# A change to a kernel

A Trainium2 kernel in raw Bass. Each change is traced through the code before it is run; then its result is given, and at the end why.

## The inputs

From the reference program:

~~~python
D_MODEL = 1024
BATCH = 1
SEQ = 512
DEPTH = 2
D_MIX = D_MODEL
A_WIDTH = D_MIX // 2
B_WIDTH = D_MIX - A_WIDTH
A_HEADS = 4
A_HEAD_DIM = A_WIDTH // A_HEADS
CHUNK = 128
B_HEADS = 4
B_VAL_DIM = B_WIDTH // B_HEADS
B_KEY_DIM = B_VAL_DIM // 2
QK_WIDTH = B_HEADS * B_KEY_DIM
GATE_RANK = 16
GATE_NORMALIZER = 16.0
N_IN = 2 * A_WIDTH + 2 * QK_WIDTH + 2 * B_WIDTH + 2 * GATE_RANK
D_FF = 2816
CONV_WIDTH = 3
EPS = 1e-6
kernel_name = "hybrid_gmlp_gla_convffn_encoder"
_drawn_inputs = setup_inputs
def setup_inputs(seed: int = 0) -> dict:
    key = jax.random.key(seed)
    ks = jax.random.split(key, 20)
    f32 = jnp.float32
    nrm = lambda k, shape, scale: jax.random.normal(k, shape, f32) * scale
    return {
        "x": nrm(ks[0], (BATCH, SEQ, D_MODEL), 1.0),
        "g_mix": 1.0 + nrm(ks[1], (DEPTH, D_MODEL), 0.02),
        "w_in": nrm(ks[2], (DEPTH, D_MODEL, N_IN), D_MODEL ** -0.5),
        "w_s": nrm(ks[3], (DEPTH, A_HEADS, CHUNK, CHUNK), CHUNK ** -0.5),
        "b_s": 1.0 + nrm(ks[4], (DEPTH, A_HEADS, CHUNK), 0.1),
        "ln_g": 1.0 + nrm(ks[5], (DEPTH, A_HEADS, A_HEAD_DIM), 0.02),
        "ln_b": nrm(ks[6], (DEPTH, A_HEADS, A_HEAD_DIM), 0.02),
        "w_gate_f": nrm(ks[7], (DEPTH, GATE_RANK, QK_WIDTH), GATE_RANK ** -0.5),
        "b_gate_f": nrm(ks[8], (DEPTH, QK_WIDTH), 0.1),
        "w_gate_b": nrm(ks[9], (DEPTH, GATE_RANK, QK_WIDTH), GATE_RANK ** -0.5),
        "b_gate_b": nrm(ks[10], (DEPTH, QK_WIDTH), 0.1),
        "g_gla": 1.0 + nrm(ks[11], (DEPTH, B_HEADS, B_VAL_DIM), 0.02),
        "w_out": nrm(ks[12], (DEPTH, D_MIX, D_MODEL), D_MIX ** -0.5),
        "g_ffn": 1.0 + nrm(ks[13], (DEPTH, D_MODEL), 0.02),
        "w_up": nrm(ks[14], (DEPTH, D_MODEL, 2 * D_FF), D_MODEL ** -0.5),
        "conv_w": nrm(ks[15], (DEPTH, CONV_WIDTH, 2 * D_FF), CONV_WIDTH ** -0.5),
        "conv_b": nrm(ks[16], (DEPTH, 2 * D_FF), 0.02),
        "w_down": nrm(ks[17], (DEPTH, D_FF, D_MODEL), D_FF ** -0.5),
        "g_final": 1.0 + nrm(ks[18], (D_MODEL,), 0.02),
    }
def setup_inputs(seed=0):
    import zlib
    import numpy as np
    out = dict(_drawn_inputs(seed))
    spreads = {}
    factors = {'ln_g': 4.7,
     'ln_b': 4.745,
     'b_gate_f': 3.6,
     'b_gate_b': 3.343,
     'g_gla': 5.315,
     'g_ffn': 2.988,
     'conv_b': 3.093,
     'g_final': 2.906}
    for name, (base, spread) in spreads.items():
        noise = np.random.default_rng([zlib.crc32(name.encode()), seed]).standard_normal(out[name].shape)
        drawn = base * np.exp(spread * noise) if base else spread * noise
        out[name] = __import__('jax').numpy.asarray(drawn.astype(out[name].dtype))
    for name, factor in factors.items():
        out[name] = (out[name] * factor).astype(out[name].dtype)
    return out
~~~

## The kernel

This version passes the check below. Parts that the changes do not touch are left out, as marked.

~~~python
from contextlib import ExitStack
import concourse.bass as bass
from concourse import mybir
F32 = mybir.dt.float32
F32R = mybir.dt.float32r
U32 = mybir.dt.uint32
ALU = mybir.AluOpType
AXIS = mybir.AxisListType
ACT = mybir.ActivationFunctionType
P = 128
D, S, DEPTH = 1024, 512, 2
KT = D // P
CH = S // P
HEADS, DK = 4, 64
# ... lines 15 to 24 left out
S1_, A11_, A12_, S2_, A22_, S3_, S4_ = range(7)
UNITS = 7
WIDE_ORDER = (A11_, A12_, S2_, S4_, S3_, S1_, A22_)
# ... lines 28 to 39 left out
PART_QUADS = (range(0, FIRST_QUADS), range(FIRST_QUADS, FIRST_QUADS + KP), range(FIRST_QUADS + KP, QUADS))
PART_TILES = (FIRST_TILES, KT, KT)
FIRST_ORDER = (A11_, A12_, S4_, S2_, S1_, A22_, S3_)
# ... lines 43 to 60 left out
LAST_OF_FIRST = unit_of(FIRST_QUADS - 1, S4_)
# ... lines 62 to 84 left out
SIDE = (["rankT", "spread", "sum"]
        + [f"keys{c}" for c in range(4)] + [f"state{s}" for s in range(3)]
# ... lines 87 to 94 left out
X_GROUPS = ((0,), (1,), (2,), (3,), (4, 5), (6, 7))
W_PARTS = (slice(0, 2 * P), slice(2 * P, 4 * P), slice(4 * P, SLAB))
def encoder(nc, xT, slabs, rank_w, gate_w, gate_b, spatial_w, spatial_b, ln_gb, gains, gla_gain, conv, consts, outT):
    with ExitStack() as ctx:
# ... lines 99 to 119 left out
        with nc.sbuf_tensor("arena", [P, 23 * S], F32) as arena:
# ... lines 121 to 160 left out
        ident, after = (consts_sb[:, i * P:(i + 1) * P] for i in range(2))
        def slot(i, n=1):
            return arena[:, i * S:(i + n) * S]
        kT, qT = [slot(0), slot(1)], [slot(2), slot(3)]
        A = [slot(h) for h in range(4)]
        keT = [slot(4 + t) for t in range(4)]
        kend = [slot(c) for c in range(4)]
        osq = keT
# ... lines 169 to 202 left out
        y = [bank[:, :] for bank in side_banks]
# ... lines 204 to 208 left out
        def side(name):
            return side_banks[PAIRED[name] if name in PAIRED else side_at[name] % RING]
# ... lines 211 to 235 left out
        side_ready = sem("side_ready")
# ... lines 237 to 250 left out
        cum_exp_done = sem("cum_exp_done")
        end_exp_done = sem("end_exp_done")
        qk_done = sem("qk_done")
        vb_done = sem("vb_done")
        keT_done, kend_done = sem("keT_done"), sem("kend_done")
# ... lines 256 to 285 left out
        kept, va_added, g_added = sem("kept"), sem("va_added"), sem("g_added")
# ... lines 287 to 311 left out
        def load_x(eng, g):
            first, n = X_GROUPS[g][0], len(X_GROUPS[g])
            rows = xT[first * P:(first + n) * P, :].rearrange("(k p) s -> p k s", p=P)
            eng.dma_start(x[:, first * S:(first + n) * S].rearrange("p (k s) -> p k s", k=n),
# ... lines 316 to 318 left out
        def _(sp):
# ... lines 320 to 326 left out
            def load_wide(L):
# ... lines 328 to 334 left out
                low_of(L, wide(S2_, 1))
                sp.wait_ge(s4_made, 16 * L + 16)
                sp.dma_start(two(wide_raw[2]), wide_block(L, 2)).then_inc(third_loaded, 16)
                low_of(L, wide(S4_, 1))
                sp.dma_start(two(wide_raw[1]), wide_block(L, 3)).then_inc(wide_loaded, 16)
                for h, unit in enumerate((wide(S3_, 0), wide(S3_, 1), wide(A22_, 0), wide(A22_, 1))):
# ... lines 341 to 363 left out
            def load_first_part(L):
# ... lines 365 to 375 left out
                low_of(L, unit_of(0, S4_))
# ... lines 377 to 386 left out
                low_of(L, unit_of(0, S3_))
                load_a11(L, 2)
                low_of(L, unit_of(1, S2_))
# ... lines 390 to 392 left out
                low_of(L, unit_of(1, S3_))
                load_down(L, 0, 0)
                low_of(L, unit_of(1, S4_))
                load_down(L, 0, 2)
                low_of(L, unit_of(2, S2_))
# ... lines 398 to 400 left out
                low_of(L, unit_of(2, S3_))
                load_a11(L, 3)
                low_of(L, unit_of(2, S4_))
# ... lines 404 to 408 left out
            def load_next_first(L, d):
                first = PART_QUADS[d][-1] + 1
                for j, load in ((1, load_a21), (0, load_a11), (2, load_a12)):
                    low_of(L, DOWN_UNIT[d] + j)
                    load(L, first)
                    if j == 0:
                        load_s2(L, first)
            def load_quads(L, d):
                first, last = PART_QUADS[d][0], PART_QUADS[d][-1]
                for j, load in ((1, load_a21), (0, load_a11), (2, load_a12)):
                    low_of(L, DOWN_UNIT[d - 1] + RING + j)
                    load(L, first + 1)
                    if j == 0:
                        load_s2(L, first + 1)
                low_of(L, DOWN_UNIT[d - 1] + RING + 3)
                load_a22(L, first)
                for q in range(first + 2, last + 1):
                    low_of(L, unit_of(q - 2, S2_))
# ... lines 427 to 429 left out
                    low_of(L, unit_of(q - 2, S3_))
                    load_a11(L, q)
                    low_of(L, unit_of(q - 2, S4_))
                    load_s2(L, q)
                    load_a12(L, q)
            def load_downs(L, d):
                last = PART_QUADS[d][-1]
                low_of(L, unit_of(last - 1, S2_))
# ... lines 438 to 440 left out
                low_of(L, unit_of(last - 1, S3_))
                load_down(L, d, 0)
                low_of(L, unit_of(last - 1, S4_))
# ... lines 444 to 446 left out
                low_of(L, unit_of(last, S3_))
                load_down(L, d, 4)
                load_down(L, d, 5)
                low_of(L, unit_of(last, S4_))
# ... lines 451 to 495 left out
            def store(half, first, n):
                w = HALVES[half]
                sp.wait_ge(final_done, half * KT + first + n)
                sp.dma_start(outT[first * P:(first + n) * P, w].rearrange("(k p) s -> p k s", p=P),
                             slot(12 + first, n).rearrange("p (k s) -> p k s", k=n)[:, :, w]
                             ).then_inc(out_stored, 16)
            stores = [(0, m, 2) for m in range(0, KT, 2)] + [(1, 0, 2), (1, 2, 2), (1, 4, 2), (1, 6, 1), (1, 7, 1)]
            for half, first, n in stores:
                store(half, first, n)
            sp.wait_ge(out_stored, 16 * len(stores))
        @block.gpsimd
        def _(pool):
# ... lines 508 to 529 left out
            def low_slabs(first, end):
                with pool.Fori(first // RING, end // RING) as q:
# ... lines 532 to 575 left out
            def low_of_wide(L, i, half):
                source = wide_raw[{A11_: 0, S3_: 0, A12_: 1, S4_: 1, A22_: 1, S2_: 2, S1_: 2}[i]]
                low(L, wide(i, half), source[:, half * SLAB:(half + 1) * SLAB])
            def mixer_lows(L):
# ... lines 580 to 595 left out
                low_of_wide(L, S2_, 0)
                low_of_wide(L, S2_, 1)
                low_of_wide(L, S4_, 0)
                low_of_wide(L, S4_, 1)
                wide_s1(L)
                for i in (S3_, S1_, A22_):
# ... lines 602 to 629 left out
            def low_of_quad(L, q, i):
                source = (raw1[PARITY[q]], raw0[PARITY[q]], raw2[PARITY[q]], s2_raw[PARITY[q]], raw(3),
                          raw0[PARITY[q]], raw2[PARITY[q]])[i]
                low(L, unit_of(q, i), raw(2) if q == 0 and i == S4_ else source)
            def low_quad(L, q, following):
# ... lines 635 to 641 left out
                low_of_quad(L, q, S2_)
# ... lines 643 to 645 left out
                low_of_quad(L, q, S3_)
                low_of_quad(L, q, S4_)
            for L in range(DEPTH):
# ... lines 649 to 665 left out
                low_of_quad(L, 0, S4_)
                low_of_quad(L, 0, S2_)
# ... lines 668 to 671 left out
                low_of_quad(L, 0, S3_)
# ... lines 673 to 688 left out
        def _(act):
# ... lines 690 to 692 left out
            def gain_hi(m, r, n=S):
                act.activation(xg_hi[:, bass.ds(m * S, n)], x[:, bass.ds(m * S, n)], ACT.Copy,
                               scale=gains_sb[:, bass.ds(r * KT + m, 1)]).then_inc(xg_hi_done, 1)
# ... lines 696 to 708 left out
            def root(name, done, count, r_ap, scale, n):
                act.wait_ge(side_ready, count)
                act.activation(r_ap, side(name)[:, 0:n], ACT.Sqrt, bias=eps[:, 0:1], scale=scale).then_inc(done, 1)
# ... lines 712 to 757 left out
            with act.Fori(0, DEPTH) as L:
# ... lines 759 to 780 left out
                def scale_first(k):
                    if k == KP - 1:
                        act.wait_ge(t_raw_done, L * 2 * KP + 1)
                    for o in range(2):
                        act.activation(m_pair_raw[k][:, o * S:(o + 1) * S], x[:, (2 * k + o) * S:(2 * k + o + 1) * S],
                                       ACT.Copy, scale=gains_sb[:, bass.ds(L * 2 * KT + 2 * k + o, 1)]
                                       ).then_inc(pair_scaled, 1)
                def first_high(k):
                    act.wait_ge(t_raw_done, L * 2 * KP + (k + 1))
                    act.activation(m_hi[:, k * 3 * H:(k + 1) * 3 * H], m_raw, ACT.Copy,
                                   scale=-1.0).then_inc(t_hi_done, 1)
# ... lines 792 to 803 left out
                for t in range(4):
                    act.wait_ge(z_ready[t % 2], L * 2 + (t // 2 + 1))
                    act.activation(softplus[t], side(f"z{t}")[:, :], ACT.Abs,
                                   bias=gate_b_sb[:, bass.ds(L * 4 + t, 1)]).then_inc(softplus_done, 1)
                    act.wait_ge(softplus_done, L * 12 + (2 * t + 1))
                    act.activation(softplus[t], softplus[t], ACT.Exp, scale=-1.0).then_inc(softplus_done, 1)
# ... lines 810 to 815 left out
                first_high(2)
                for t in range(4):
                    cum = side(f"z{t}")
                    act.wait_ge(cum_done, L * 16 + 4 * (t + 1))
                    act.activation(qd[t], cum[:, :], ACT.Exp, scale=1.0 / 16).then_inc(cum_exp_done, 1)
                    act.activation(ki[t], cum[:, :], ACT.Exp, scale=-1.0 / 16).then_inc(cum_exp_done, 1)
                    edge = P - 1 if t < 2 else 0
                    act.activation(decay[:, t * CH:(t + 1) * CH],
                                   cum[:, :].rearrange("p (c i) -> p c i", c=CH)[:, :, edge],
                                   ACT.Exp, scale=1.0 / 16).then_inc(cum_exp_done, 1)
                    act.activation(total[:, t * CH:(t + 1) * CH],
                                   cum[:, :].rearrange("p (c i) -> p c i", c=CH)[:, :, edge],
                                   ACT.Copy, scale=1.0 / 16).then_inc(total_done, 1)
                high_after_values(A11_, 1, 0, first_loaded, 1, 3)
                high_after_values(A12_, 0, 1, wide_loaded, 2, 2)
                first_high(3)
                for t in range(CH):
                    acc_at(N_VB + t + 1)
                    if t == CH - 1:
                        high_after_values(A12_, 1, 1, wide_loaded, 2, 3)
                    act.activation(vb[t], acc[t][:, :], ACT.Copy, scale=rstd[:, t:t + 1]).then_inc(vb_done, 1)
                for t in range(4):
# ... lines 838 to 844 stand in the diff
                def gelu_va(t):
                    act.wait_ge(va_added, L * 6 + (t + 1 if t < 2 else t + 3))
                    vt = va[:, t * S:(t + 1) * S]
                    act.activation(vt, vt, ACT.Gelu, scale=rstd[:, t:t + 1]).then_inc(va_gelu, 1)
                def copy_score(h):
                    act.wait_ge(scored[h % 2], L * 4 + (2 * (h // 2) + 1))
                    act.activation(A[h], side(f"score_f{h}")[:, :], ACT.Copy).then_inc(score_copied, 1)
                def gelu_u(h):
                    act.wait_ge(u_lin, L * 4 + (h + 1))
                    uh = u[:, h * S:(h + 1) * S]
                    act.activation(uh, uh, ACT.Gelu).then_inc(u_gelu, 1)
                def square_o(h):
                    act.wait_ge(o_summed, L * 4 + (h + 1))
                    act.activation(osq[h], side(f"o{h}")[:, :], ACT.Square).then_inc(osq_done, 1)
                def ln_root(half):
                    w = slice(half * 8, half * 8 + 8)
                    act.wait_ge(mv_done, L * 16 + (8 * half + 8))
                    act.activation(ln_std[:, w], mv[:, :].rearrange("p (a b) -> p a b", b=2)[:, w, 1], ACT.Sqrt,
                                   bias=eps[:, 0:1]).then_inc(ln_std_done, 1)
                def silu_g(t):
                    act.wait_ge(g_added, L * 4 + (t + 3 if t < 2 else t - 1))
                    act.activation(g[t], g[t], ACT.Silu, scale=rstd[:, t:t + 1]).then_inc(g_silu, 1)
                def high_gated(h):
                    side_wait(f"turned{h}")
                    act.activation(featT(True, h), side(f"turned{h}")[:, :], ACT.Copy,
                                   scale=gla_sb[:, bass.ds(L * HEADS + h, 1)]).then_inc(feat_hi_done, 1)
# ... lines 871 to 873 left out
                high_wide(S2_, 0, 2, third_added, 3, 2)
# ... lines 875 to 878 left out
                high_wide(S2_, 1, 2, third_added, 3, 2)
                high_wide(S4_, 0, 1, s4_made, 1, 1)
# ... lines 881 to 883 left out
                high_wide(S4_, 1, 1, s4_made, 1, 1)
                gelu_va(0)
                gelu_va(1)
                high_wide(S3_, 0, 0, s3_made, 1, 1)
# ... lines 888 to 891 left out
                high_wide(S3_, 1, 0, s3_made, 1, 1)
# ... lines 893 to 901 left out
                for t in (2, 3, 0, 1):
                    act.activation(g[t], acc[t % 2][:, :], ACT.Copy).then_inc(kept, 1)
# ... lines 904 to 912 left out
                act.activation(o_std[:, :], o_sum[:, :], ACT.Sqrt, bias=eps[:, 0:1],
                               scale=1.0 / P).then_inc(o_std_done, 1)
# ... lines 915 to 932 left out
                def scale_pair(k):
                    for o in range(2):
                        act.activation(pair_raw[:, o * S:(o + 1) * S], x[:, (2 * k + o) * S:(2 * k + o + 1) * S],
                                       ACT.Copy, scale=gains_sb[:, bass.ds((L * 2 + 1) * KT + 2 * k + o, 1)]
                                       ).then_inc(pair_scaled, 1)
                def t_high(k):
# ... lines 939 to 941 left out
                    act.activation(t_hi[:, k * 3 * H:(k + 1) * 3 * H], t_raw, ACT.Copy,
                                   scale=-1.0).then_inc(t_hi_done, 1)
                def out_gain(m):
# ... lines 945 to 949 left out
                    act.activation(y[m % 2][:, 0:n], x[:, m * S:m * S + n], ACT.Copy,
                                   scale=gains_sb[:, bass.ds((L * 2 + 1) * KT + m, 1)]).then_inc(gain_copied, 1)
# ... lines 952 to 967 left out
                def high_s2(q):
                    act.wait_ge(s2_added[PARITY[q]], loads(q))
                    high(unit_of(q, S2_), s2_raw[PARITY[q]])
# ... lines 971 to 973 left out
                def high_s3(q):
                    act.wait_ge(s3_added[PARITY[q]], loads(q))
                    high(unit_of(q, S3_), raw0[PARITY[q]])
                def high_s4(q):
                    act.wait_ge(s4_added[PARITY[q]], loads(q))
                    high(unit_of(q, S4_), raw2[PARITY[q]] if q else raw(2))
# ... lines 980 to 990 left out
                def centre(q, j):
# ... lines 992 to 994 left out
                    act.activation(z[j], y[j], ACT.Identity, scale=conv_sb[:, bass.ds(coef + 1, 1)],
# ... lines 996 to 1002 left out
                def copy(q, unit, bank, to):
                    act.wait_ge(acc_ready, L * NU + (unit_of(q, unit) + 1))
                    act.activation(to, acc[bank][:, :], ACT.Copy).then_inc(copied, 1)
                def quad_step(d, q):
                    first, last = PART_QUADS[d][0], PART_QUADS[d][-1]
                    if q > first:
                        centre(q - 1, 1)
                    high_s2(q)
                    if q > first:
# ... lines 1012 to 1014 left out
                    if q > first:
# ... lines 1016 to 1020 left out
                    if q > first:
                        silu(q - 1, 1)
                    high_s4(q)
                    if q > first:
                        feat_high(q - 1, 0)
                        act.wait_ge(c12_added, quad_at(q))
                    copy(q, S2_, 1, u2_copy)
# ... lines 1028 to 1031 left out
                    if q > first:
# ... lines 1033 to 1037 left out
                    copy(q, S3_, 1, u3_copy)
# ... lines 1039 to 1042 left out
                def second_step():
# ... lines 1044 to 1054 left out
                    copy(1, S2_, 1, u2_copy)
# ... lines 1056 to 1058 left out
                    copy(1, S3_, 1, u3_copy)
# ... lines 1060 to 1116 left out
                copy(0, S2_, 1, u2_copy)
# ... lines 1118 to 1121 left out
                copy(0, S3_, 1, p1_copy)
# ... lines 1123 to 1148 left out
            def root_half(half):
                c = slice(half * CH // 2, (half + 1) * CH // 2)
                act.wait_ge(side_ready, DEPTH * NSIDE + 2 * half + 1)
                act.activation(std[:, c], last_sum[half][:, c], ACT.Sqrt, bias=eps[:, 0:1],
                               scale=1.0 / D).then_inc(std_done, 1)
# ... lines 1154 to 1160 left out
        def _(dve):
            def gain_lo(m, r):
                w = bass.ds(m * S, S)
                dve.wait_ge(xg_hi_done, r * KT + m + 1)
                dve.scalar_tensor_tensor(out=xg_lo[:, w], in0=x[:, w], scalar=gains_sb[:, bass.ds(r * KT + m, 1)],
                                         in1=xg_hi[:, w].bitcast(F32), op0=ALU.mult,
# ... lines 1167 to 1201 left out
            with dve.Fori(0, DEPTH) as L:
# ... lines 1203 to 1210 left out
                dve.tensor_tensor(rankT[:, :], side("rankT")[:, :], rstdT[:, :],
                                  ALU.mult).then_inc(rankT_done, 1)
                with dve.If(L < DEPTH - 1):
                    rank_lo(L + 1)
                for t in range(2):
                    acc_at(N_K + t + 1)
                    dve.tensor_tensor(kT[t], acc[t][:, :], rstdT[:, :], ALU.mult).then_inc(kT_done, 1)
                def first_low(k):
                    w = slice(k * 3 * H, (k + 1) * 3 * H)
                    dve.wait_ge(t_hi_done, L * 2 * KP + (k + 1))
                    dve.scalar_tensor_tensor(out=m_lo[:, w], in0=m_raw, scalar=-1.0, in1=m_hi[:, w].bitcast(F32),
                                             op0=ALU.mult, op1=ALU.subtract).then_inc(t_ready, 1)
                for t in range(2):
                    acc_at(N_Q + t + 1)
                    dve.scalar_tensor_tensor(out=qT[t], in0=acc[2 + t][:, :], scalar=DK ** -0.5, in1=rstdT[:, :],
                                             op0=ALU.mult, op1=ALU.mult).then_inc(qT_done, 1)
                    if t == 0:
                        first_low(0)
                for t in range(4):
                    z_t = side(f"z{t}")[:, :]
                    dve.wait_ge(softplus_done, L * 12 + (2 * t + 1))
                    dve.tensor_scalar(z_t, z_t, gate_b_sb[:, bass.ds(L * 4 + t, 1)], 0.0, ALU.add,
                                      ALU.min).then_inc(negative_done, 1)
                first_low(1)
                for t in range(4):
                    dve.wait_ge(softplus_done, L * 12 + (8 + t + 1))
                    dve.wait_ge(negative_done, L * 4 + (t + 1))
                    for c in range(CH):
                        first, last = c * P, (c + 1) * P - 1
                        w = slice(first, last + 1) if t < 2 else slice(last, first - 1 if c else None, -1)
                        dve.tensor_tensor_scan(side(f"z{t}")[:, w], side(f"z{t}")[:, w], softplus[t][:, w], 0.0,
# ... lines 1242 to 1258 stand in the diff
                    vt = va[:, t * S:(t + 1) * S]
                    dve.tensor_tensor(vt, vt, acc[2 + t % 2][:, :], ALU.add).then_inc(va_added, 1)
                def add_g(t, products, bank):
                    acc_at(N_WIDE + 2 * products)
                    dve.wait_ge(kept, L * 8 + 8)
                    dve.scalar_tensor_tensor(out=g[t], in0=acc[bank][:, :], scalar=-1.0, in1=g[t],
# ... lines 1265 to 1272 stand in the diff
                                side("state0")[:, :]).then_inc(state_done, 1)
                for s in range(1, 3):
                    side_wait(f"state{s}")
                    dve.wait_ge(state_done, L * 9 + (1 + 4 * (s - 1)))
                    for dr in range(4):
                        chunk = s if dr < 2 else CH - 1 - s
                        dve.scalar_tensor_tensor(out=state[:, s, dr // 2, dr % 2, :],
                                                 in0=state[:, s - 1, dr // 2, dr % 2, :],
# ... lines 1281 to 1286 stand in the diff
                        i = t * HEADS + h
                        dve.bn_stats(bn[:, i * 6:(i + 1) * 6], va[:, i * P:(i + 1) * P]).then_inc(bn_done, 1)
                    for h in range(HEADS):
                        i = t * HEADS + h
                        dve.wait_ge(bn_done, L * 16 + (i + 1))
                        on_its_own(dve)
                        dve.bn_aggr(mv[:, i * 2:(i + 1) * 2], bn[:, i * 6:(i + 1) * 6]).then_inc(mv_done, 1)
                def scale_u(h):
                    acc_at(N_U + h + 1)
                    dve.tensor_tensor(u[:, h * S:(h + 1) * S], acc[(h + 2) % RING][:, :], rstdT[:, :],
                                      ALU.mult).then_inc(u_lin, 1)
                def select_scores(h):
                    dve.wait_ge(scored[h % 2], L * 4 + (2 * (h // 2) + 2))
                    dve.wait_ge(score_copied, L * 4 + (h + 1))
                    on_its_own(dve)
                    dve.copy_predicated(A[h].rearrange("p (c i) -> p c i", c=CH),
                                        after.bitcast(U32).unsqueeze(1).broadcast_to([P, CH, P]),
                                        side(f"score_b{h}")[:, :].rearrange("p (c i) -> p c i", c=CH)
                                        ).then_inc(score_done, 1)
                def layernorm(t):
                    for h in range(HEADS):
                        i = t * HEADS + h
                        vi = va[:, i * P:(i + 1) * P]
                        dve.tensor_scalar(vi, vi, mv[:, i * 2:i * 2 + 1], ln_rstd[:, i:i + 1],
                                          ALU.subtract, ALU.mult).then_inc(vhat_done, 1)
                    vt = va[:, t * S:(t + 1) * S]
                    dve.wait_ge(vhat_done, L * 16 + 4 * (t + 1))
                    dve.tensor_tensor(vt, vt, ln_sb[:, 0:S], ALU.mult).then_inc(vn_done, 1)
# ... lines 1315 to 1320 left out
                def scale_o(h):
                    dve.tensor_tensor(A[h].rearrange("p (c e) -> p c e", c=CH),
                                      side(f"o{h}")[:, :].rearrange("p (c e) -> p c e", c=CH),
                                      o_rstd[:, h * CH:(h + 1) * CH].unsqueeze(2).broadcast_to([P, CH, P]),
                                      ALU.mult).then_inc(o_scaled, 1)
                def add_bias(h):
                    side_wait(f"mix{h}")
                    dve.tensor_tensor(mt[h].rearrange("p (c i) -> p c i", c=CH),
                                      side(f"mix{h}")[:, :].rearrange("p (c i) -> p c i", c=CH),
                                      spatial_b_sb[:, h * P:(h + 1) * P].unsqueeze(1).broadcast_to([P, CH, P]),
                                      ALU.add).then_inc(mixed, 1)
                def mix_u(h):
                    dve.wait_ge(mixed, L * 4 + (h + 1))
                    dve.wait_ge(u_gelu, L * 4 + (h + 1))
                    dve.tensor_tensor(mt[h], mt[h], u[:, h * S:(h + 1) * S], ALU.mult).then_inc(u_mixed, 1)
# ... lines 1336 to 1340 left out
                def gate_o(h):
# ... lines 1342 to 1344 left out
                    dve.tensor_tensor(oh, oh, g_of[:, h, :, :], ALU.mult).then_inc(o_gated, 1)
                def low_gated(h):
                    dve.wait_ge(feat_hi_done, L * NF + (h + 1))
                    dve.scalar_tensor_tensor(out=featT(False, h), in0=side(f"turned{h}")[:, :],
                                             scalar=gla_sb[:, bass.ds(L * HEADS + h, 1)],
                                             in1=featT(True, h).bitcast(F32), op0=ALU.mult,
# ... lines 1351 to 1363 left out
                add_va(2, 4, kept, L * 8 + 2)
                add_va(3, 4, kept, L * 8 + 2)
# ... lines 1366 to 1368 left out
                add_va(2, 6, va_added, L * 6 + 2)
                add_va(3, 6, va_added, L * 6 + 2)
# ... lines 1371 to 1376 left out
                ln_scale(1)
                layernorm(2)
                dve.wait_ge(o_std_done, L + 1)
                dve.reciprocal(o_rstd[:, :], o_std[:, :]).then_inc(o_rstd_done, 1)
                dve.wait_ge(o_rstd_done, L + 1)
                for h in range(HEADS):
                    scale_o(h)
                layernorm(3)
                add_g(0, 7, 0)
                add_g(1, 7, 1)
                scale_u(0)
                gate_o(0)
                gate_o(1)
                scale_u(1)
                gate_o(2)
                gate_o(3)
                for h in range(HEADS):
                    add_bias(h)
                mix_u(0)
                mix_u(1)
                scale_u(2)
                for h in range(HEADS):
# ... lines 1399 to 1407 stand in the diff
                    dve.wait_ge(acc_ready, n + 1)
                    dve.tensor_tensor(x[:, bass.ds(m * S, S)], x[:, bass.ds(m * S, S)], acc[j][:, :],
                                      ALU.add).then_inc(x_done, 1)
                def t_low(k):
                    t1 = t1_raw[:, k * H:(k + 1) * H]
                    dve.wait_ge(t1_hi_done, (L * 2 + 1) * KP + (k + 1))
                    dve.tensor_tensor(xg12_lo[:, k, :], t1, xg12_hi[:, k, :].bitcast(F32),
                                      ALU.subtract).then_inc(t1_ready, 1)
                    w = slice(k * 3 * H, (k + 1) * 3 * H)
                    dve.wait_ge(t_hi_done, (L * 2 + 1) * KP + (k + 1))
                    dve.scalar_tensor_tensor(out=t_lo[:, w], in0=t_raw, scalar=-1.0, in1=t_hi[:, w].bitcast(F32),
                                             op0=ALU.mult, op1=ALU.subtract).then_inc(t_ready, 1)
                def feat_low(tile, k, b):
                    dve.wait_ge(feat_hi_done, L * NF + (KT + tile + 1))
                    dve.tensor_tensor(featT(False, k), gated[b], featT(True, k).bitcast(F32),
                                      ALU.subtract).then_inc(feat_ready, 1)
                def quad_at(q):
                    return L * QUADS + q
                def halves(bank):
                    return bank.rearrange("p (r s) -> p r s", r=2)
                def add_c11(q):
                    dve.wait_ge(acc_ready, L * NU + (unit_of(q, A12_) + 1))
                    dve.wait_ge(copied, (quad_at(q) * COPIES + 2))
                    dve.tensor_tensor(y_of[:, 0, :, 0, :], halves(acc[0][:, :]), halves(p1_copy),
                                      ALU.add).then_inc(c11_added, 1)
                def add_c12(q):
                    dve.wait_ge(acc_ready, L * NU + (unit_of(q, S4_) + 1))
                    dve.tensor_tensor(y_of[:, 0, :, 1, :], halves(acc[bank_of(q)[0]][:, :]), halves(u2_copy),
                                      ALU.add).then_inc(c12_added, 1)
                def add_c22(q):
                    dve.wait_ge(feat_ready, L * NF + (KT + 2 * q))
                    dve.wait_ge(copied, (quad_at(q) * COPIES + 4))
                    dve.scalar_tensor_tensor(out=y_of[:, 1, :, 1, :], in0=halves(acc[1][:, :]), scalar=-1.0,
                                             in1=halves(p5_copy), op0=ALU.mult,
                                             op1=ALU.subtract).then_inc(c22_added, 1)
                def add_c21(q):
                    dve.scalar_tensor_tensor(out=y_of[:, 1, :, 0, :], in0=halves(acc[bank_of(q)[1]][:, :]), scalar=-1.0,
                                             in1=halves(u3_copy), op0=ALU.mult,
                                             op1=ALU.subtract).then_inc(c21_added, 1)
                def first_c11():
# ... lines 1448 to 1450 left out
                    dve.tensor_tensor(y_of[:, 0, :, 0, :], halves(acc[0][:, :]), halves(u3_copy),
                                      ALU.add).then_inc(c11_added, 1)
                def first_rest():
                    c12 = y_of[:, 0, :, 1, :]
                    dve.wait_ge(copied, quad_at(0) * COPIES + 3)
                    dve.tensor_tensor(c12, halves(acc[2][:, :]), halves(u2_copy), ALU.add).then_inc(first_c12, 1)
                    dve.wait_ge(first_c12, L + 1)
                    dve.tensor_tensor(c12, c12, halves(p5_copy), ALU.add).then_inc(c12_added, 1)
                    scale(0, 0)
                    scale(0, 2)
                    dve.wait_ge(copied, quad_at(0) * COPIES + 4)
                    for t, bank, copy, added in ((1, 1, p5_copy, c22_added), (0, 0, p1_copy, c21_added)):
                        dve.scalar_tensor_tensor(out=y_of[:, 1, :, t, :], in0=halves(acc[bank][:, :]), scalar=-1.0,
                                                 in1=halves(copy), op0=ALU.mult, op1=ALU.subtract).then_inc(added, 1)
                    scale(0, 1)
                def scale(q, j):
                    for added in ((c21_added, c22_added) if j % 2 else (c11_added, c12_added)):
                        dve.wait_ge(added, quad_at(q) + 1)
                    dve.tensor_tensor(y[j], y[j], rstdT[:, :], ALU.mult).then_inc(scaled[j], 1)
                def taps(q, j):
                    coef = ((L * FT + (2 * q + j // 2)) * 2 + j % 2) * 4
                    dve.wait_ge(centred[j], quad_at(q) + 1)
                    for tap, to, of in ((0, z[j][:, 1:S], y[j][:, 0:S - 1]),
                                        (2, z[j][:, 0:S - 1], y[j][:, 1:S])):
                        dve.scalar_tensor_tensor(out=to, in0=of,
                                                 scalar=conv_sb[:, bass.ds(coef + tap, 1)], in1=to,
                                                 op0=ALU.mult, op1=ALU.add).then_inc(tapped[j], 1)
                        dve.wait_ge(tapped[j], quad_at(q) * 2 + (tap // 2 + 1))
                def gate(q, b):
                    dve.wait_ge(silu_made[b], quad_at(q) + 1)
                    dve.tensor_tensor(gated[b], silu_of[b], z[2 * b + 1], ALU.mult).then_inc(gate_made[b], 1)
                def quad_low(q, b):
                    feat_low(2 * q + b, feat_of(q) + b, b)
                def convolve(q):
                    add_c12(q)
                    scale(q, 0)
                    taps(q, 1)
                    scale(q, 2)
                    taps(q, 0)
                    scale(q, 3)
# ... lines 1491 to 1496 left out
                def first_convolve():
                    taps(0, 0)
                    taps(0, 1)
                    scale(0, 3)
# ... lines 1501 to 1506 left out
                def convolve_last(q):
                    add_c12(q)
                    scale(q, 0)
                    taps(q, 1)
                    taps(q, 0)
                    scale(q, 2)
                    gate(q, 0)
                    scale(q, 3)
# ... lines 1515 to 1519 left out
                def quad_step(d, q):
# ... lines 1521 to 1527 left out
                    scale(q, 1)
# ... lines 1529 to 1602 left out
            def diagonal(half):
# ... lines 1604 to 1607 left out
                dve.tensor_tensor(diag[:, HALVES[half]].rearrange("p (c i) -> p c i", c=CH // 2),
                                  ident.unsqueeze(1).broadcast_to([P, CH // 2, P]),
                                  rstd[:, c].unsqueeze(2).broadcast_to([P, CH // 2, P]),
                                  ALU.mult).then_inc(diag_done, 1)
            def finish(half, m):
# ... lines 1613 to 1615 left out
                dve.scalar_tensor_tensor(out=xg_out(m)[:, w], in0=x[:, m * S:(m + 1) * S][:, w],
                                         scalar=gains_sb[:, col:col + 1], in1=last_spread[half],
                                         op0=ALU.mult, op1=ALU.mult).then_inc(final_done, 1)
# ... lines 1619 to 1633 left out
        def _(pe):
            def three(out, w_pair, a_pair, first, last):
                (wh, wl), (ah, al) = w_pair, a_pair
                pe.matmul(out, wh, ah, start=first, stop=False)
# ... lines 1638 to 1664 left out
            def token_sums(name, r):
                pe.wait_ge(ssq_added, (r + 1) * KT)
                for c in range(CH):
                    last = pe.matmul(side(name)[:, c:c + 1], ssq[:, c * P:(c + 1) * P], ones[:, 0:1],
# ... lines 1669 to 1673 left out
            def spread(name, d):
                pe.matmul(side(name)[:, :], ones[:, :], d, start=True, stop=True).then_inc(side_ready, 1)
# ... lines 1676 to 1678 left out
            for L in range(DEPTH):
# ... lines 1680 to 1714 left out
                for k in range(KT):
                    for part in range(2):
                        last = pe.matmul(side("rankT")[:, :], rank_split[:, k * P:(k + 1) * P],
# ... lines 1718 to 1724 left out
                pe.wait_ge(rankT_done, L + 1)
                pe.wait_ge(par_loaded, L * 64 + 64)
                for t in range(4):
                    a = (t % 2) * DK
                    pe.matmul(side(f"z{t}")[:, :], gate_sb[a:a + DK, t * P:(t + 1) * P], rankT[a:a + DK, :],
                              start=True, stop=True).then_inc(z_ready[t % 2], 1)
                slab_wait(3)
                project(3, xg)
                def values():
                    for n, s in enumerate(VALUE_ORDER):
                        slab_wait(N_VB + s)
                        for kk in range(2):
                            k = 2 * s + kk
                            first, last_k = n == 0 and kk == 0, n == RING - 1 and kk == 1
                            for t in range(CH):
                                if first:
                                    pe.wait_ge(*((kT_done, L * 2 + (t + 1)) if t < 2 else (qT_done, L * 2 + (t - 1))))
                                (wh, wl), (ah, al) = w_block(s, kk * S, S), xg(k, t * P, P)
                                pe.matmul(acc[t][:, :], ah, wh, start=first, stop=False)
                                pe.matmul(acc[t][:, :], al, wh, start=False, stop=False)
                                last = pe.matmul(acc[t][:, :], ah, wl, start=False, stop=last_k)
                                if last_k:
# ... lines 1747 to 1754 stand in the diff
                            for t in range(2):
                                ah, al = stationary(k, t)
                                out = acc[bank + t][:, :]
                                pe.matmul(out, ah, wh, start=(first and k == 0), stop=False, skip_group_check=True)
                                pe.matmul(out, al, wh, start=False, stop=False, skip_group_check=True)
                                last = pe.matmul(out, ah, wl, start=False, stop=(k == KP - 1), skip_group_check=True)
                        last.then_inc(acc_ready, 1)
                def plain(odd, at):
                    return lambda k, t: xg(2 * k + odd, at * H + t * P, P)
                def combined(i):
                    def stationary(k, t):
                        a = k * 3 * H + (i - 2) * H + t * P
                        return m_hi[:, a:a + P], m_lo[:, a:a + P]
                    return stationary
                def combined_first(k, t):
                    a = k * H + t * P
                    return m1_hi[:, a:a + P], m1_lo[:, a:a + P]
                def keys():
                    pe.wait_ge(keT_done, L * 4 + 4)
                    for c in range(CH):
                        for t in range(4):
                            last = pe.transpose(side(f"keys{c}")[:, t * P:(t + 1) * P],
                                                keT[t][:, c * P:(c + 1) * P], ident)
                        last.then_inc(side_ready, 1)
                def states():
                    for s in range(3):
                        pe.wait_ge(kend_done, L * 4 + 4)
                        for d, c in ((0, s), (1, CH - 1 - s)):
                            for h in range(HEADS):
                                a = (h % 2) * DK
                                last = pe.matmul(side(f"state{s}")[a:a + DK, (2 * d + h // 2) * P:(2 * d + h // 2 + 1) * P],
# ... lines 1786 to 1788 left out
                def score_pair(pair):
# ... lines 1790 to 1793 left out
                    for c in range(CH):
                        early, late = slice(c * P, c * P + DK), slice(c * P + DK, (c + 1) * P)
                        every = slice(c * P, (c + 1) * P)
                        for d, keys, queries in ((0, early, every), (1, late, every), (0, late, late), (1, early, early)):
                            rows = slice(0, DK) if keys == early else slice(DK, P)
                            for h in heads:
                                a = (h % 2) * DK
                                last = pe.matmul(side(f"score_{'fb'[d]}{h}")[rows, queries],
                                                 ki[2 * d + pair][a:a + DK, keys],
# ... lines 1803 to 1810 left out
                def o_pair(pair):
                    heads = (2 * pair, 2 * pair + 1)
                    for h in heads:
# ... lines 1814 to 1816 left out
                        for c in range(CH):
                            w = slice(c * P, (c + 1) * P)
                            pe.matmul(side(f"o{h}")[:, w], A[h][:, w], vb[c][:, h * P:(h + 1) * P],
                                      start=(c == 0), stop=False)
                    for n, (c, d, s) in enumerate(carried):
                        w = slice(c * P, (c + 1) * P)
                        for h in heads:
                            a = (h % 2) * DK
                            last = pe.matmul(side(f"o{h}")[:, w], qd[2 * d + pair][a:a + DK, w],
                                             state[a:a + DK, s, d, pair, :], start=False, stop=(n == len(carried) - 1))
                            if n == len(carried) - 1:
                                last.then_inc(o_summed, 1)
                carried = ([(c, 0, c - 1) for c in range(1, CH)] + [(c, 1, 2 - c) for c in range(CH - 1)])
                def mix(h):
                    for c in range(CH):
                        last = pe.matmul(side(f"mix{h}")[:, c * P:(c + 1) * P], va[:, (c * 4 + h) * P:(c * 4 + h + 1) * P],
                                         spatial_sb[:, h * P:(h + 1) * P], start=True, stop=True)
                    last.then_inc(side_ready, 1)
                def turn(h):
                    for c in range(CH):
                        w = slice(c * P, (c + 1) * P)
                        last = pe.transpose(side(f"turned{h}")[:, w], A[h][:, w], ident)
                    last.then_inc(side_ready, 1)
                values()
                pe.wait_ge(vb_done, L * 4 + 2)
                wide_product(0, A11_, plain(0, 0), True)
                pe.wait_ge(vb_done, L * 4 + 4)
                wide_product(2, A12_, plain(1, 0), True)
# ... lines 1845 to 1852 stand in the diff
                wide_product(2, S4_, plain(1, 1), True)
                score_pair(1)
                pe.wait_ge(kept, L * 8 + 4)
                wide_product(0, S3_, combined(3), False)
                pe.wait_ge(va_added, L * 6 + 4)
                pe.wait_ge(t1_ready, L * 2 * KP + KP)
                wide_product(2, S1_, combined_first, True)
                o_pair(0)
                o_pair(1)
                pe.wait_ge(kept, L * 8 + 8)
                wide_product(0, A22_, combined(4), True)
                bank_read = [(g_added, L * 4 + (h + 1)) for h in range(HEADS)]
                for h in range(HEADS):
                    slab_wait(N_U + h)
                    pe.wait_ge(*bank_read[h])
                    project((h + 2) % RING, xg, unit=N_U + h)
                    if h == 1:
                        pe.wait_ge(vn_done, L * 8 + 8)
                        for i in range(HEADS):
                            pe.wait_ge(o_scaled, L * 4 + (i + 1))
                            mix(i)
                    elif h == 2:
                        for i in range(HEADS):
                            pe.wait_ge(o_gated, L * 4 + (i + 1))
                            pe.wait_ge(mixed, L * 4 + (i + 1))
                            turn(i)
                for q in range(KT // RING):
                    for j in (1, 2, 3):
                        pe.wait_ge(lo_done, L * NU + q * RING + (N_OUT + j + 1 + RING))
# ... lines 1882 to 1887 left out
                def product(bank, unit, moving, first, pairs=range(KP), ready=None):
                    slab_wait(unit)
                    for k in pairs:
                        if ready is not None:
                            pe.wait_ge(*ready(k))
                        for r in range(2):
                            wh, wl = weights(unit, r * (SLAB // 2) + k * P, P)
                            xh, xl = moving(k)
                            out = acc[bank][:, r * H:(r + 1) * H]
                            pe.matmul(out, wh, xh, start=(first and k == 0 and r == 0), stop=False,
# ... lines 1898 to 1912 left out
                def first_products():
# ... lines 1914 to 1928 left out
                    product(2, unit_of(0, S4_), b22, True)
                    pe.wait_ge(copied, L * QUADS * COPIES + 1)
                    product(1, unit_of(0, S2_), t2, False, early, t_pair)
# ... lines 1932 to 1934 left out
                    product(1, unit_of(0, S2_), t2, False, late, t_pair)
# ... lines 1936 to 1938 left out
                    product(1, unit_of(0, S3_), t3, False)
                def up_products(d, q):
                    quads = L * QUADS + q
                    own, other = bank_of(q)
                    def free(added, bank):
                        if q == PART_QUADS[d][0]:
                            pe.wait_ge(x_done, L * NX + RING + d * KT + RING + bank + 1)
# ... lines 1946 to 1956 left out
                    product(1, unit_of(q, S2_), t2, False)
# ... lines 1958 to 1960 left out
                    product(1, unit_of(q, S3_), t3, False)
                    product(own, unit_of(q, S4_), b22, False)
# ... lines 1963 to 2027 left out
def kernel(x, g_mix, w_in, w_s, b_s, ln_g, ln_b, w_gate_f, b_gate_f, w_gate_b, b_gate_b,
# ... lines 2029 to 2053 left out
    R = G + B_W
    every = range(0, D)
    slabs = []
    for l in range(DEPTH):
# ... lines 2058 to 2063 left out
        for first in range(FIRST_TILES - KT, FT, KT):
            tiles = range(max(first, 0), first + KT)
# ... lines 2066 to 2099 left out
~~~

## The check

Each version is built for the chip and then run in the instruction-level simulator with its race detector on. The run must end, and the outputs must be finite and agree with the reference within bounds. A version can fail by a data race, a semaphore race, a deadlock, NaN or inf, wrong values, a read of memory that it has not written, or a refusal by the build. The simulator fills memory that was never written with NaN and refuses most reads of bytes that still belong to an earlier tile. The race detector takes semaphore waits and drains, with what follows from them, as order. Queue order serves between TensorE's matmuls and transposes, except in the row-tile case below; on another engine it does not order a compute instruction's write after an earlier compute instruction's read, whatever the distance. It also counts as data races, when nothing orders them, two engines on one PSUM bank and 32-partition quadrant, reads included; two matmuls from different row tiles of one tiling mode into one bank and quadrant; and two Pool instructions in which different Q7 cores both read or both write the same 16 partitions, the cores being counted from each operand's start partition. A wait on an engine's compute instruction covers its earlier compute instructions. Most reads of SBUF or PSUM bytes last written under another tensor's name are refused, padding included.

## Change 1, to the kernel above

~~~diff
--- before.py
+++ after.py
@@ -838,7 +838,7 @@
                     act.wait_ge(total_done, L * 4 + (t + 1))
                     for c in range(CH):
                         w = slice(c * P, (c + 1) * P)
-                        act.activation(keT[t][:, w], side(f"z{t}")[:, w], ACT.Exp, scale=-1.0 / 16,
+                        act.activation(side(f"z{t}")[:, w], side(f"z{t}")[:, w], ACT.Exp, scale=-1.0 / 16,
                                        bias=total[:, t * CH + c:t * CH + c + 1]).then_inc(end_exp_done, 1)
                 def keep(t):
                     act.activation(va[:, t * S:(t + 1) * S], acc[t % 2][:, :], ACT.Copy).then_inc(kept, 1)
@@ -1242,17 +1242,20 @@
                                                ALU.add, ALU.subtract).then_inc(cum_done, 1)
                 first_low(2)
                 dve.wait_ge(qT_done, L * 2 + 2)
-                for t in range(4):
+                def decay_queries_and_keys(t):
                     dve.wait_ge(cum_exp_done, L * 12 + (3 * t + 2))
                     dve.tensor_tensor(qd[t], qd[t], qT[t % 2], ALU.mult).then_inc(qk_done, 1)
                     dve.tensor_tensor(ki[t], ki[t], kT[t % 2], ALU.mult).then_inc(qk_done, 1)
+                for t in range(3):
+                    decay_queries_and_keys(t)
                 first_low(3)
                 for t in range(4):
                     dve.wait_ge(end_exp_done, L * 16 + 4 * (t + 1))
-                    dve.tensor_tensor(keT[t], keT[t], kT[t % 2], ALU.mult).then_inc(keT_done, 1)
+                    dve.tensor_tensor(keT[t], side(f"z{t}")[:, :], kT[t % 2], ALU.mult).then_inc(keT_done, 1)
                 for c in range(CH):
                     side_wait(f"keys{c}")
                     dve.tensor_copy(kend[c], side(f"keys{c}")[:, :]).then_inc(kend_done, 1)
+                decay_queries_and_keys(3)
                 def add_va(t, products, before, n):
                     acc_at(N_WIDE + 2 * products)
                     dve.wait_ge(before, n + (t % 2 + 1))
@@ -1265,8 +1268,6 @@
                                              op0=ALU.mult, op1=ALU.subtract).then_inc(g_added, 1)
                 dve.wait_ge(t1_hi_done, L * 2 * KP + KP)
                 dve.tensor_tensor(m1_lo[:, :], m1_raw, m1_hi[:, :].bitcast(F32), ALU.subtract).then_inc(t1_ready, KP)
-                add_va(0, 2, kept, L * 8)
-                add_va(1, 2, kept, L * 8)
                 side_wait("state0")
                 dve.wait_ge(cum_exp_done, L * 12 + 12)
                 dve.tensor_copy(state[:, 0, :, :, :].rearrange("p d r e -> p (d r e)"),
@@ -1281,6 +1282,8 @@
                                                  scalar=decay[:, dr * CH + chunk:dr * CH + chunk + 1],
                                                  in1=side(f"state{s}")[:, dr * P:(dr + 1) * P],
                                                  op0=ALU.mult, op1=ALU.add).then_inc(state_done, 1)
+                add_va(0, 2, kept, L * 8)
+                add_va(1, 2, kept, L * 8)
                 def norm_sums(t):
                     dve.wait_ge(va_gelu, L * 4 + (t + 1))
                     for h in range(HEADS):
@@ -1399,9 +1402,9 @@
                     low_gated(h)
                 low_mixed(0)
                 low_mixed(1)
+                scale_u(3)
                 mix_u(2)
                 low_mixed(2)
-                scale_u(3)
                 mix_u(3)
                 low_mixed(3)
                 def add_to_x(n, m, j):
@@ -1747,8 +1750,8 @@
                                     last.then_inc(acc_ready, counted(N_VB + RING - 1) if t == CH - 1 else 1)
                         if n < RING - 1:
                             last.then_inc(group_used, 1)
-                def wide_product(bank, i, stationary, first):
-                    for half in range(2):
+                def wide_product(bank, i, stationary, first, halves=(0, 1)):
+                    for half in halves:
                         slab_wait(wide(i, half))
                         for k in (2 * half, 2 * half + 1):
                             wh, wl = weights(wide(i, half), (k % 2) * S, S)
@@ -1845,8 +1848,9 @@
                 keys()
                 pe.wait_ge(t_ready, L * 2 * KP + KP)
                 pe.wait_ge(kept, L * 8 + 2)
-                wide_product(0, S2_, combined(2), False)
+                wide_product(0, S2_, combined(2), False, (0,))
                 states()
+                wide_product(0, S2_, combined(2), False, (1,))
                 pe.wait_ge(qk_done, L * 8 + 8)
                 score_pair(0)
                 pe.wait_ge(va_added, L * 6 + 2)
~~~

### Trace

**Step 1. The diff, hunk by hunk.**
- ACT: the end exponential writes `side(f"z{t}")[:, w]` (PSUM) in place instead of `keT[t][:, w]`. It still increments `end_exp_done`.
- DVE: the query/key loop becomes `decay_queries_and_keys(t)`, called for t = 0..2 before `first_low(3)` and for t = 3 after the four `kend` copies. `keT[t]` now reads `side(f"z{t}")` as in0. Semaphores touched: `qk_done`, `keT_done`, `kend_done`.
- DVE: `add_va(0..1)` moves from before `side_wait("state0")` to after the state recurrence. It increments `va_added`.
- DVE: `scale_u(3)` moves ahead of `mix_u(2)`. It reads acc bank (3+2)%4 = 1 and increments `u_lin`.
- PE: `wide_product` gains `halves`. The S2_ product on banks 0 and 1 is split around `states()`.

**Step 2. In-place exponential on ACT.** ACT's earlier reads of the same bank are the `qd`, `ki`, `decay` and `total` activations, of which `total` comes last. Could the new write overtake those reads? The line `act.wait_ge(total_done, L * 4 + (t + 1))` waits on the last of the four for this t, and a wait on an engine's compute instruction covers its earlier compute instructions. The DVE scans that wrote the bank come before `act.wait_ge(cum_done, L * 16 + 4 * (t + 1))`. The four chunks write disjoint columns. Output and input are fp32 in PSUM, and the Trainium skill's PSUM page lets ScalarE read PSUM and write 4-byte dtypes there. This write is ordered.

**Step 3. DVE reading the z bank.** For t = 0, L = 0, `dve.wait_ge(end_exp_done, 4)` matches four chunk increments. For t = 3 the count is 16, which again matches. The `tensor_tensor` has one PSUM input and one SBUF input, which is legal. Can `keys0` overwrite a z bank before that read? `pe.wait_ge(keT_done, L * 4 + 4)` stands before every transpose, and the four `keT` products are the z banks' last readers. That closes the bank reuse.

The `keT` slots 4..7 are now first written by DVE after `end_exp_done`, so ACT's earlier work is covered. Some other earlier users of those slots are in left-out lines.

**Step 4. Where the moved t = 3 call reads.** The call performs:
- `dve.tensor_tensor(qd[t], qd[t], qT[t % 2], ALU.mult)` with `qT[1]`;
- `dve.tensor_tensor(ki[t], ki[t], kT[t % 2], ALU.mult)` with `kT[1]`.

The layout line is `kT, qT = [slot(0), slot(1)], [slot(2), slot(3)]`, so `kT[1]` is slot 1 and `qT[1]` is slot 3. Further down stands `kend = [slot(c) for c in range(4)]`. So `kend[1]` is slot 1 and `kend[3]` is slot 3: the same bytes of `arena`, columns 512..1023 and 1536..2047.

DVE order at L = 0 after the change:
- calls t = 0, 1, 2 bring `qk_done` to 6;
- `first_low(3)`;
- four `keT` products bring `keT_done` to 4;
- `kend[0]`, `kend[1]`, `kend[2]`, `kend[3]` are copied from the key banks, bringing `kend_done` to 4;
- call t = 3 reads slot 3, then slot 1.

In the earlier order all four calls came before the copies. The chain `keT_done` → PE transposes → `side_wait(f"keys{c}")` then ordered those reads ahead of the overwrite. The t = 3 reads now fall outside that chain.

**Step 5. Is the read after the copy ordered?** The last write to slot 3 is `dve.tensor_copy(kend[c], ...)` with c = 3, immediately before the call. The call's only wait is `dve.wait_ge(cum_exp_done, L * 12 + (3 * t + 2))`, here 11. That is an ACT semaphore, raised before ACT began the end exponentials, so it says nothing about `kend_done`. No printed DVE line waits on `kend_done`; its visible waiter is PE in `states()`.

Could DVE queue order serve? The Trainium skill's VectorE page says that the DRAIN does not make a same-engine read-after-write safe, and that AWS's compiler treats such a pair as needing a semaphore. The check takes waits and drains as order; queue order, which it grants between TensorE's matmuls and transposes except in the row-tile case, does not serve between these two DVE compute instructions. The passing code waits on its own results elsewhere too, for example `dve.wait_ge(qT_done, L * 2 + 2)` before reading `qT`. So the copy into slot 3 and the read of `qT[1]` are two conflicting accesses that nothing orders, on every schedule.

**Step 6. Values, even in program order.** With the copies complete, `qd[3]` is multiplied by `kend[3]` and `ki[3]` by `kend[1]`, that is, by transposed decayed keys instead of queries and keys. The backward scores and carried outputs of pair 1 are wrong but finite. All the bytes belong to one tensor, `arena`, so the refusal for another tensor's name does not apply. Wrong values would show only when outputs are compared, after the race.

**Step 7. Remaining hunks.**
- PE split: `last.then_inc(acc_ready, 1)` stands inside the half loop, so two increments are kept. `first` is False and `stop` falls at k = KP − 1 in the second call. The state matmuls go to side banks, so the open groups of banks 0 and 1 are untouched.
- Cycle question: `states()` needs `kend_done` 4, which comes from DVE before its state waits. The second S2_ half follows, and `add_va(0)` waits for it after the state recurrence. `score_pair(0)` needs `qk_done` 8, and the t = 3 call is issued before the state waits. The later `va_added` 2 wait precedes only later products. No cycle shows in the printed lines.
- `scale_u(3)`: it needs project 3 on PE, issued after the `turn` calls, whose `o_gated` and `mixed` come from DVE lines before `scale_u(2)` and the `low_gated` loop. It depends on neither `mix_u(2)` nor `low_mixed(2)` in the printed lines. `mix_u(3)` still waits `u_gelu`.

**Step 8. Weighing.** The in-place exponential and the PE split hold up. The moved t = 3 call reads slots 3 and 1 just after DVE rewrote them as `kend`, with no wait on `kend_done`. The race in the first layer is certain and is met before the output comparison that would show the wrong products. The expected outcome is a reported data race on `arena`, with wrong values behind it.

Verdict before the run: it fails with a data race (chance of passing: 3 in 100).

### Result

The version failed with a data race.

~~~text
RaceCondition: Single-core race (core 0)
READ(arena) without proper synchronization with prior op WRITE(arena) which is DVE instruction #63, but this READ is only synchronized with DVE instructions through #59.
Prior Instruction I-4928 : DVE TensorCopy wait:S[side_ready]>=R[DVE_tmp_4925] out=[dt.float32@arena_set+1536:[[11776, 128], [1, 512]]] in=[dt.float32@sides_set+512:[[2048, 128], [1, 512]]]  update:S[kend_done]++1
Current Instruction I-4930 : DVE TensorTensor wait:S[cum_exp_done]>=R[DVE_tmp_4853] out=[dt.float32@arena_set+5632:[[11776, 128], [1, 512]]] in=[dt.float32@arena_set+5632:[[11776, 128], [1, 512]], dt.float32@arena_set+1536:[[11776, 128], [1, 512]]] op=AluOpType.mult  update:S[qk_done]++1
~~~

## Trying a fix

Step 5 found this. The write of #63, `arena` offset 1536, is `kend[3]`; the read is `qT[1]`, synchronized only through #59, the last `keT` product. The call must precede that product, so that `keT_done`, the transposes and `side_ready` order its reads before the copies.

~~~diff
--- before.py
+++ after.py
@@ -1250,4 +1250,5 @@
                     decay_queries_and_keys(t)
                 first_low(3)
+                decay_queries_and_keys(3)
                 for t in range(4):
                     dve.wait_ge(end_exp_done, L * 16 + 4 * (t + 1))
@@ -1256,5 +1257,4 @@
                     side_wait(f"keys{c}")
                     dve.tensor_copy(kend[c], side(f"keys{c}")[:, :]).then_inc(kend_done, 1)
-                decay_queries_and_keys(3)
                 def add_va(t, products, before, n):
                     acc_at(N_WIDE + 2 * products)
~~~

The t = 3 reads now precede all `keT` products. PE's wait for four `keT_done` increments covers them, and `side_ready` carries that order to each `kend` copy. `qk_done` still reaches 8 per layer, and the call needs only ACT's earlier exponentials. The split S2_ product, moved `add_va` and early `scale_u(3)` had little or no chance to fail before; left-out aliases there remain the main risk, a modest one. Chance of passing: 88 in 100.

The patched version passed the check.

The run confirms that the earlier call cures the fault, with no wait added; the patched version was not run on a chip. It gives up deferring the call past the copies, but keeps it behind `first_low(3)`. "Must precede" is too strong: with the call between that product and the copies, a DVE wait for all of the layer's `qk_done` increments before the first copy would order its reads too. "Needs only" omits `qT` and `kT`. The other hunks passed together; none was tested alone.

## Why change 1 failed

The check's statement decides the case: waits and drains count as order, while queue order serves between TensorE's matmuls and transposes, except in the row-tile case, and not between compute instructions on DVE. Before the change, the t = 3 reads preceded the fourth `keT` product, so the wait for four `keT_done` covered them. A chip would be harmed (not run): the skill's VectorE page denies that the DRAIN makes such a read safe, and in program order the operands are already `kend`.

The trace in hindsight. The forecast of the trace was right. Steps 4 and 5 decided it and hold.

Step 7 is false in "`add_va(0)` waits for it", said of the second S2_ half. `add_va(0, 2, kept, L * 8)` asks for `N_WIDE + 2 * products`, that is 4 half-products: the two halves each of A11_ and A12_. S2_ is the third product, and the first `add_va` count that includes it is the one in `add_va(2, 4, ...)`. The body of `acc_at` is left out, so this rests on its argument. The cycle verdict does not change.

Step 2's list of ACT's earlier reads of the z bank is not complete: the `ACT.Abs` activation also reads `side(f"z{t}")`. It comes before the four listed reads on ACT, so the wait on `total_done` covers it too and the step's conclusion holds.

Step 6's wrong products are absent from the patched version, which multiplies before the copies. Its pass fits step 7's finding of no cycle, and step 8's view that the in-place exponential and the PE split hold up, though only with all these hunks together.

To carry over. When an instruction is moved later past writes, map each operand to its bytes and look for another name on those bytes written in between. If there is one, then as long as the two names share those bytes the read must stay before that write and be ordered before it; a wait for the write would end the race but leave the instruction reading the new data.
